# A change to a kernel

A Trainium2 kernel in Tile for eight cores. Each change is traced through the code before it is run; then its result is given, and at the end why.

## The inputs

From the reference program:

~~~python
D_MODEL = 2048
BATCH = 1
SEQ = 256
DEPTH = 2
N_A = DEPTH // 2
N_B = DEPTH - N_A
DIFF_HEADS = 16
DIFF_HEAD_DIM = D_MODEL // DIFF_HEADS // 2
DIFF_V_DIM = 2 * DIFF_HEAD_DIM
SB_HEADS = 16
SB_HEAD_DIM = D_MODEL // SB_HEADS
D_FF = -(-8 * D_MODEL // (3 * 256)) * 256
N_BUCKETS = 32
MAX_DISTANCE = 128
Q_BLOCK = 128
RMS_EPS = 1e-5
kernel_name = "yoco_diff_stickbreaking_trunk"
_drawn_inputs = setup_float32
def setup_float32(seed: int = 0) -> dict:
    key = jax.random.key(0)
    ks = jax.random.split(key, 20)
    D, F = D_MODEL, D_FF
    f32 = jnp.float32
    def w(k, shape, fan_in):
        return jax.random.normal(k, shape, f32) * (fan_in ** -0.5)
    def gain(k, shape):
        return 1.0 + 0.02 * jax.random.normal(k, shape, f32)
    return {
        "x": jax.random.normal(ks[0], (BATCH, SEQ, D), f32),
        "rel_bias": 0.5 * jax.random.normal(ks[1], (N_BUCKETS, DIFF_HEADS), f32),
        "attn_norm_g": gain(ks[2], (DEPTH, D)),
        "ffn_norm_g": gain(ks[3], (DEPTH, D)),
        "diff_w_qkv": w(ks[4], (N_A, D, 3 * D), D),
        "diff_w_o": w(ks[5], (N_A, D, D), D),
        "diff_lambda_q1": 0.1 * jax.random.normal(ks[6], (N_A, DIFF_HEAD_DIM), f32),
        "diff_lambda_k1": 0.1 * jax.random.normal(ks[7], (N_A, DIFF_HEAD_DIM), f32),
        "diff_lambda_q2": 0.1 * jax.random.normal(ks[8], (N_A, DIFF_HEAD_DIM), f32),
        "diff_lambda_k2": 0.1 * jax.random.normal(ks[9], (N_A, DIFF_HEAD_DIM), f32),
        "diff_subln_g": gain(ks[10], (N_A, DIFF_V_DIM)),
        "kv_norm_g": gain(ks[11], (D,)),
        "sb_w_kv": w(ks[12], (D, 2 * D), D),
        "sb_w_q": w(ks[13], (N_B, D, D), D),
        "sb_w_o": w(ks[14], (N_B, D, D), D),
        "ffn_w_gate": w(ks[15], (DEPTH, D, F), D),
        "ffn_w_up": w(ks[16], (DEPTH, D, F), D),
        "ffn_w_down": w(ks[17], (DEPTH, F, D), F),
        "final_norm_g": gain(ks[18], (D,)),
    }
def setup_float32(seed=0):
    import zlib
    import numpy as np
    out = dict(_drawn_inputs(seed))
    spreads = {}
    factors = {'ffn_norm_g': 3.427,
     'diff_lambda_q1': 2.866,
     'diff_lambda_k2': 8.0,
     'diff_subln_g': 3.328,
     'kv_norm_g': 18.65,
     'final_norm_g': 8.072}
    for name, (base, spread) in spreads.items():
        noise = np.random.default_rng([zlib.crc32(name.encode()), seed]).standard_normal(out[name].shape)
        drawn = base * np.exp(spread * noise) if base else spread * noise
        out[name] = __import__('jax').numpy.asarray(drawn.astype(out[name].dtype))
    for name, factor in factors.items():
        out[name] = (out[name] * factor).astype(out[name].dtype)
    return out
def setup_inputs():
    return {k: jnp.asarray(v).astype(jnp.bfloat16) for k, v in setup_float32(0).items()}
~~~

## The kernel

This version passes the check below.

~~~python
import math
import ml_dtypes
import numpy as np
import concourse.bass as bass
from concourse import mybir
AF = mybir.ActivationFunctionType
OP = mybir.AluOpType
AX = mybir.AxisListType
F32 = mybir.dt.float32
BF = mybir.dt.bfloat16
FH = mybir.dt.float16
ET = mybir.EngineType
MESH = ("core_a", "core_b", "hbm")
GROUPS = [list(range(8))]
EPS = 1e-5
SC = 2.0 ** -5
BIG = -1.0e30
N_BUCKETS = 32
MAX_DISTANCE = 128
def input_shard_spec():
    col3 = (None, None, MESH)
    return {
        "rel_bias": (None, MESH),
        "ffn_norm_g": (None, MESH),
        "final_norm_g": (MESH,),
        "diff_w_o": col3,
        "sb_w_q": col3,
        "sb_w_o": col3,
        "ffn_w_gate": col3,
        "ffn_w_up": col3,
    }
def _bucket(n):
    max_exact = N_BUCKETS // 2
    n = np.maximum(n, 0)
    nf = np.maximum(n, 1).astype(np.float32)
    large = max_exact + (
        np.log(nf / np.float32(max_exact)).astype(np.float32)
        / np.float32(math.log(MAX_DISTANCE / max_exact))
        * np.float32(N_BUCKETS - max_exact)
    ).astype(np.int32)
    large = np.minimum(large, N_BUCKETS - 1)
    return np.where(n < max_exact, n, large)
def _bias_table():
    rel = 255 - np.arange(384)
    tab = np.zeros((33, 384), np.float32)
    b = _bucket(rel)
    for i in range(384):
        if rel[i] >= 0:
            tab[b[i], i] = 1.0
        else:
            tab[32, i] = BIG
    return tab
def kernel(tc, ins, outs):
    nc = tc.nc
    x = ins["x"]
    out = outs[0]
    pid = nc.sync.partition_id()
    tabs = np.zeros((128, 3, 128), np.float32)
    tabs[:, 0, :] = np.eye(128)
    tabs[:, 1, :] = np.eye(128)[::-1]
    qi = np.arange(128)
    tabs[:, 2, :] = np.where(qi[None, :] < qi[:, None], 0.0, BIG)
    tabs_d = nc.inline_tensor(tabs.astype(ml_dtypes.bfloat16), name="tabs")
    bias_d = nc.inline_tensor(_bias_table().astype(ml_dtypes.bfloat16), name="bias_onehot")
    prev_dma = []
    window = [790000]
    def wload(dst, src):
        d = nc.sync.dma_start(out=dst, in_=src)
        ahead = 0
        for p, size in reversed(prev_dma):
            if ahead >= window[0]:
                tc.add_manual_dep(
                    d.ins,
                    p.ins.name,
                    mybir.DependencyInfo(mybir.DependencyClass.Sync, mybir.DependencyReason.DATA),
                    reason="bounded prefetch",
                )
                break
            ahead += size
        prev_dma.append((d, 2 * int(np.prod(dst.shape))))
        return d
    with (
        tc.tile_pool(name="const", bufs=1) as cp,
        tc.tile_pool(name="weights", bufs=1) as wp,
        tc.tile_pool(name="gather", bufs=1) as gp,
        tc.tile_pool(name="work", bufs=2) as kp,
        tc.tile_pool(name="dram", bufs=1, space=bass.MemoryType.DRAM) as dp,
        tc.tile_pool(name="psum", bufs=1, space=bass.MemoryType.PSUM) as pp,
        tc.manual_schedule(engines={ET.PE, ET.SP, ET.DVE, ET.Activation, ET.Pool}),
    ):
        og = [gp.tile([128, 8, 256], FH, name=f"og{t}") for t in range(2)]
        hg = [gp.tile([128, 8, 128], F32, name=f"hg{t}") for t in range(2)]
        stats = [gp.tile([128, 3, 8], F32, name=f"stats{t}") for t in range(2)]
        ag = [[gp.tile([128, 8, n, 128], FH, name=f"ag{i}{t}") for i, n in enumerate((2, 2, 2))] for t in range(2)]
        fg = [gp.tile([128, 8, 129], F32, name=f"fg{t}") for t in range(2)]
        parts = [ag[t][0][:].rearrange("p r n f -> p r (n f)") for t in range(2)]
        kvg = [fg[t][:, :, 0:128] for t in range(2)]
        early = wp.tile([128, 6, 2048], BF, name="early", tag="wd")
        xn = [early[:, t] for t in range(2)]
        xT = early[:, 2:4].rearrange("p a n -> p (a n)").bitcast(FH).rearrange("p (j n) -> p j n", j=16)
        junk = early[:, 4]
        shared = [b[:] for t in range(2) for b in (og[t], hg[t], stats[t], *ag[t], fg[t])]
        def load_xn(t):
            for hf in range(2):
                C = slice(hf * 1024, hf * 1024 + 1024)
                wload(xn[t][:, C], x[0, t * 128:(t + 1) * 128, C])
        tabs_b = cp.tile([128, 3, 128], BF, name="tabs_b")
        bias_b = cp.tile([33, 384], BF, name="bias_b")
        nc.gpsimd.dma_start(out=tabs_b[:], in_=tabs_d[:])
        nc.scalar.dma_start(out=bias_b[:], in_=bias_d[:])
        load_xn(0)
        grow = cp.tile([32, 128], BF, name="grow")
        grow2 = cp.tile([64, 128], BF, name="grow2")
        rb = cp.tile([33, 2], BF, name="rb")
        warm = cp.tile([128, 128], BF, name="warm")
        nc.vector.memset(warm[:], 1.0)
        nc.vector.memset(rb[:], 1.0)
        nc.vector.memset(grow[:], 0.0)
        nc.gpsimd.memset(grow2[:], 0.0)
        ag_ = ins["attn_norm_g"]
        fg_ = ins["ffn_norm_g"]
        nc.scalar.dma_start(out=rb[0:32, :], in_=ins["rel_bias"][:, :])
        nc.scalar.dma_start(out=grow[0:16, :], in_=ag_[0].rearrange("(a b) -> a b", b=128))
        w_qkv = ins["diff_w_qkv"][0].rearrange("(j p) n -> p j n", p=128)
        wqkv0 = [wp.tile([128, 16, 256], BF, name=f"wqkv0_{i}") for i in range(3)]
        def load_cols(w, src, off, n):
            st = 16 // n
            for q in range(n):
                js = slice(q * st, (q + 1) * st)
                wload(w[:, js, :], src[:, js, off])
        def load_qkv(i):
            load_cols(wqkv0[i], w_qkv, bass.ds(pid * 256 + 2048 * i, 256), 2)
        xs = cp.tile([128, 2, 256], BF, name="xs")
        lamv = cp.tile([128, 4, 64], BF, name="lamv")
        gfin = cp.tile([128, 256], BF, name="gfin")
        load_qkv(1)
        load_qkv(0)
        load_qkv(2)
        load_xn(1)
        wload(xs[:], x[0].rearrange("(t p) n -> p t n", p=128)[:, :, bass.ds(pid * 256, 256)])
        for i, n in enumerate(("q1", "k1", "q2", "k2")):
            nc.gpsimd.dma_start(out=lamv[:, i, :], in_=ins[f"diff_lambda_{n}"][:, :].to_broadcast([128, 64]))
        def late_loads():
            rows = lambda ap: ap.rearrange("(a b) -> a b", b=128)
            nc.gpsimd.dma_start(out=grow2[0:2, :], in_=rows(fg_[0]))
            nc.gpsimd.dma_start(out=grow2[2:4, :], in_=rows(fg_[1]))
            nc.gpsimd.dma_start(out=grow2[4:5, :], in_=ins["diff_subln_g"][:, :])
            nc.gpsimd.dma_start(out=grow2[5:21, :], in_=rows(ins["kv_norm_g"][:]))
            nc.gpsimd.dma_start(out=grow2[21:37, :], in_=rows(ag_[1]))
        full = slice(0, 256)
        def load_o(src, name, tag):
            w = wp.tile([128, 16, 256], BF, name=name, tag=tag)
            load_cols(w, src[0].rearrange("(j p) n -> p j n", p=128), full, 4)
            return w
        wg1 = wp.tile([128, 16, 768], BF, name="wg1")
        wg2 = wp.tile([128, 16, 640], BF, name="wg2")
        def load_gu(layer):
            g = ins["ffn_w_gate"][layer].rearrange("(j p) n -> p j n", p=128)
            u = ins["ffn_w_up"][layer].rearrange("(j p) n -> p j n", p=128)
            for w, d0, src, lo, hi, n in (
                (wg2, 0, u, 0, 256, 4),
                (wg1, 0, g, 0, 320, 4),
                (wg2, 256, g, 320, 704, 8),
                (wg1, 320, u, 256, 704, 8),
            ):
                load_cols(w[:, :, d0:d0 + hi - lo], src, slice(lo, hi), n)
        def load_down0():
            d = ins["ffn_w_down"][0]
            for C in (slice(0, 1024), slice(1024, 2048)):
                for lo, hi, i in ((0, 256, 0), (320, 448, 2), (256, 320, 5), (448, 704, 3)):
                    for k in range(max(1, (hi - lo) // 128)):
                        n = min(128, hi - lo)
                        wload(wdl[0:n, i + k, C], d[bass.ds(pid * 704 + lo + 128 * k, n), C])
        def load_down1(after):
            prev_dma.append((after, window[0]))
            d = ins["ffn_w_down"][1].rearrange("(r f) n -> r f n", r=8)
            mine = bass.ds(pid * 256, 256)
            dx = ins["ffn_w_down"][1].rearrange("(s e f) n -> e f s n", e=2, f=704)
            for lo, hi, i in ((0, 256, 0), (320, 448, 2), (448, 704, 3)):
                n = (hi - lo) // 128
                for r in range(8):
                    wload(wd[:, r, i:i + n], d[r, lo:hi, mine].rearrange("(i p) n -> p i n", p=128))
                if i == 2:
                    for e in range(2):
                        wload(wdx[e * 64:(e + 1) * 64], dx[e, 256:320, :, mine])
        wo0 = load_o(ins["diff_w_o"], "wo0", "wo0")
        window[0] = 600000
        load_gu(0)
        def load_l1():
            w_kv = ins["sb_w_kv"][:, :].rearrange("(j p) n -> p j n", p=128)
            wk1 = wp.tile([128, 16, 256], BF, name="wk1", tag="wqkv0_1")
            wv1 = wp.tile([128, 16, 256], BF, name="wv1", tag="wqkv0_2")
            load_cols(wk1, w_kv, bass.ds(pid * 256, 256), 4)
            wq1 = load_o(ins["sb_w_q"], "wq1", "wqkv0_0")
            load_cols(wv1, w_kv, bass.ds(pid * 256 + 2048, 256), 4)
            return wk1, wv1, wq1
        identb, flipb, maskb = tabs_b[:, 0, :], tabs_b[:, 1, :], tabs_b[:, 2, :]
        identf_t = cp.tile([128, 128], F32, name="identf")
        identf = identf_t[:]
        identh_t = cp.tile([128, 128], FH, name="identh")
        identh = identh_t[:]
        onesb = cp.tile([128, 1], BF, name="onesb")
        nc.vector.memset(onesb[:], 1.0)
        mhalf = cp.tile([128, 4], F32, name="mhalf")
        nc.vector.memset(mhalf[:], -0.5)
        zer = cp.tile([128, 256], F32, name="zer")
        nc.gpsimd.memset(zer[:], 0.0)
        hv, sq, rgs = [None, None], [None, None], [None, None]
        qz = cp.tile([128, 2, 2, 2, 128], FH, name="qz")
        nc.vector.memset(qz[:], 0.0)
        actl = [cp.tile([128, 6, 128], FH, name=f"actl{t}") for t in range(2)]
        asx = [cp.tile([128, 2, 128], FH, name=f"asx{t}") for t in range(2)]
        for t in range(2):
            nc.gpsimd.memset(asx[t][:], 0.0)
            nc.gpsimd.memset(actl[t][64:128, 5, :], 0.0)
        kT = cp.tile([128, 2, 256], FH, name="kT")
        vN = [cp.tile([128, 256], FH, name=f"vN{t}") for t in range(2)]
        kT1 = cp.tile([128, 2, 256], FH, name="kT1")
        qT1 = cp.tile([128, 2, 256], FH, name="qT1")
        vN1 = [cp.tile([128, 256], FH, name=f"vN1{t}") for t in range(2)]
        gcol = cp.tile([128, 64], F32, name="gcol")
        hank = cp.tile([128, 2, 256], BF, name="hank")
        nlam = cp.tile([128, 1], F32, name="nlam")
        def mmt():
            return pp.tile([128, 512], F32, name="mm", tag="mm", bufs=3)
        def tpt(dt, n):
            return pp.tile([128, n], dt, name="tp", tag="tp", bufs=2)
        def sct():
            return pp.tile([128, 512], F32, name="sc", tag="sc", bufs=2)
        def avt():
            return av_bank[:, 0:256]
        av_bank = pp.tile([128, 512], F32, name="av_bank")
        wmp = av_bank[:, 256:384]
        def setup_small():
            ps = tpt(BF, 32)
            nc.tensor.transpose(ps[:], grow[:], identb[0:32, 0:32])
            nc.vector.tensor_scalar_mul(gcol[:, 0:16], ps[:, 0:16], SC)
        def setup_g2():
            ps = tpt(BF, 64)
            nc.tensor.transpose(ps[:], grow2[:], identb[0:64, 0:64])
            nc.scalar.activation(gcol[:, 16:20], ps[:, 0:4], AF.Copy, scale=SC)
            nc.scalar.activation(gcol[:, 20:21], ps[:, 4:5], AF.Copy, scale=0.8)
            nc.scalar.copy(gcol[:, 21:53], ps[:, 5:37])
        def setup_bias():
            ps = mmt()
            nc.tensor.matmul(ps[0:2, 0:384], lhsT=rb[:], rhs=bias_b[:], start=True, stop=True)
            cb = cp.tile([2, 384], BF, name="cb")
            nc.vector.tensor_copy(cb[:], ps[0:2, 0:384])
            for m in range(2):
                row = cb[m:m + 1, 0:256]
                src = bass.AP(tensor=row.tensor, offset=row.offset, ap=[list(row.ap[0]), [1, 128], [1, 256]])
                nc.gpsimd.dma_start(out=hank[:, m, :], in_=src)
        def warmup(n):
            for _ in range(n):
                nc.tensor.matmul(wmp, lhsT=warm[:], rhs=warm[:], start=True, stop=True)
        def setup_lam():
            lp = cp.tile([128, 2, 64], F32, name="lp")
            nc.gpsimd.tensor_tensor(lp[:, 0, :], lamv[:, 0, :], lamv[:, 1, :], op=OP.mult)
            nc.gpsimd.tensor_tensor(lp[:, 1, :], lamv[:, 2, :], lamv[:, 3, :], op=OP.mult)
            ls = cp.tile([128, 2], F32, name="ls")
            for i in range(2):
                nc.scalar.activation(lp[:, i, :], lp[:, i, :], AF.Copy, accum_out=ls[:, i:i + 1])
            le = cp.tile([128, 2], F32, name="le")
            nc.scalar.activation(le[:], ls[:], AF.Exp)
            lam_init = 0.8 - 0.6 * math.exp(-0.3 * 0)
            nc.gpsimd.tensor_tensor(nlam[:], le[:, 1:2], le[:, 0:1], op=OP.subtract)
            nc.gpsimd.tensor_scalar(nlam[:], nlam[:], -lam_init, None, op0=OP.add)
        def rsqrt(ss, eps, name, n=1):
            r = kp.tile([128, n], F32, name=f"r{name}", tag=f"r{name}")
            if eps is not None:
                nc.gpsimd.tensor_scalar(ss, ss, eps, None, op0=OP.add)
            nc.gpsimd.tensor_tensor(r[:], ss, mhalf[:, 0:n], op=OP.pow)
            return r
        def bcast(r, name):
            ps = tpt(F32, 128)
            nc.tensor.matmul(ps[:], lhsT=r[:, 0:1].to_broadcast([128, 128]), rhs=identf, start=True, stop=True)
            rbc = kp.tile([128, 128], F32, name=f"rbc{name}", tag="rbc", bufs=4)
            nc.scalar.copy(rbc[:], ps[:])
            return rbc
        def bc2(ap, n):
            return ap.unsqueeze(1).to_broadcast([ap.shape[0], n, ap.shape[1]])
        def pair(ap):
            return ap.rearrange("p (a b) -> p a b", a=2)
        class Link:
            def __init__(self, cc):
                self.cc, self.n = cc, 0
            def send(self, dst, src, pat="R p f -> S p R f"):
                sem = self.cc.sems[self.n]
                self.n += 1
                inc = self.cc.remote_dma_broadcast_einops(dst, src, remote_sem=sem, repeat=pat)
                self.cc.wait_inc(sem, inc, acquire=[dst])
            def exchange(self, dst, src):
                sem = self.cc.sems[self.n]
                self.n += 1
                inc = self.cc.remote_dma_broadcast_einops(dst, src, remote_sem=sem, rearrange="R p S f -> S p R f")
                self.cc.wait_inc(sem, inc, acquire=[dst])
        link = [None]
        def send(*a):
            link[0].send(*a)
        def proj_T(w, rhs_of, ps, n=1, mid=None):
            st = 16 // n
            for q in range(n):
                for m in range(2):
                    for j in range(q * st, (q + 1) * st):
                        nc.tensor.matmul(
                            ps[:, m * 128:(m + 1) * 128],
                            lhsT=w[:, j, m * 128:(m + 1) * 128],
                            rhs=rhs_of(j),
                            start=j == 0 and m == 0,
                            stop=j == 15 and m == 1,
                        )
                    if mid and m == 0 and q == n - 1:
                        mid()
        def proj_N(w, lhs_of, ps, mid=None):
            for j in range(16):
                if mid and j == 8:
                    mid()
                nc.tensor.matmul(ps[:, 0:256], lhsT=lhs_of(j), rhs=w[:, j, :], start=j == 0, stop=j == 15)
        rx, rxb = [None, None], [None, None]
        def xpose(t, groups, on_act=()):
            T = slice(t * 128, (t + 1) * 128)
            for q in groups:
                ps = tpt(BF, 512)
                for i in range(4):
                    j = q * 4 + i
                    nc.tensor.transpose(ps[:, i * 128:(i + 1) * 128], xn[t][:, j * 128:(j + 1) * 128], identb)
                if q in on_act:
                    for i in range(4):
                        j = q * 4 + i
                        nc.scalar.activation(
                            xT[:, j, T], ps[:, i * 128:(i + 1) * 128], AF.Copy, scale=gcol[:, j:j + 1]
                        )
                else:
                    nc.vector.tensor_tensor(
                        xT[:, q * 4:q * 4 + 4, T],
                        ps[:].rearrange("p (a b) -> p a b", a=4),
                        gcol[:, q * 4:q * 4 + 4].unsqueeze(2).to_broadcast([128, 4, 128]),
                        op=OP.mult,
                    )
                if t == 0 and q < 3:
                    warmup(2)
        def xstat(t):
            ss = kp.tile([128, 2], F32, name="ssx")
            sc = 2048.0 ** -0.5 / 32.0
            nc.scalar.activation(junk[:, 0:1024], xn[t][:, 0:1024], AF.Square, scale=sc, accum_out=ss[:, 0:1])
            if t == 0:
                nc.scalar.activation(junk[:, 1024:], xn[t][:, 1024:], AF.Square, scale=sc, accum_out=ss[:, 1:2])
            else:
                nc.vector.tensor_tensor_reduce(
                    junk[:, 1024:2048], xn[t][:, 1024:2048], xn[t][:, 1024:2048], sc * sc, 0.0,
                    OP.mult, OP.add, ss[:, 1:2],
                )
            s1 = kp.tile([128, 1], F32, name="ssx1")
            nc.gpsimd.tensor_scalar(s1[:], ss[:, 0:1], ss[:, 1:2], EPS / 1024.0, op0=OP.add, op1=OP.add)
            rx[t] = rsqrt(s1[:], None, f"x{t}")
        def resid():
            for t in range(2):
                ps = tpt(BF, 256)
                for c in range(2):
                    nc.tensor.transpose(ps[:, c * 128:(c + 1) * 128], xs[:, t, c * 128:(c + 1) * 128], identb)
                hv[t] = kp.tile([128, 2, 128], F32, name=f"hTx{t}", tag=f"hT{t}", bufs=2)
                nc.scalar.copy(hv[t][:], pair(ps[:]))
        def gained(t, g0):
            rg = kp.tile([128, 2, 128], F32, name=f"rg{t}", tag=f"rg{t}", bufs=1)
            for c in range(2):
                nc.scalar.activation(rg[:, c, :], hv[t][:, c, :], AF.Copy, scale=gcol[:, g0 + c:g0 + c + 1])
            rgs[t] = rg
        kq = {}
        def k0_mm(t, mid=None):
            kq["k"] = mmt()
            proj_T(wqkv0[1], lambda j: xT[:, j, t * 128:(t + 1) * 128], kq["k"], 2 - t, mid)
        def k0_out(t):
            rxb[t] = bcast(rx[t], f"x{t}")
            nc.vector.tensor_tensor(
                kT[:, :, t * 128:(t + 1) * 128], pair(kq["k"][:, 0:256]), bc2(rxb[t][:], 2), op=OP.mult
            )
        def q0_mm(t, mid=None):
            kq["q"] = mmt()
            proj_T(wqkv0[0], lambda j: xT[:, j, t * 128:(t + 1) * 128], kq["q"], 2 - t, mid)
        def q0_out(t):
            ps = kq["q"]
            for s in range(2):
                P = slice(64 * s, 64 * s + 64)
                nc.vector.scalar_tensor_tensor(
                    qz[P, t, :, s, :], pair(ps[P, 0:256]), 0.125, bc2(rxb[t][P, :], 2), op0=OP.mult, op1=OP.mult
                )
        def v0(t):
            ps = mmt()
            proj_N(wqkv0[2], lambda j: xT[:, j, t * 128:(t + 1) * 128], ps)
            nc.scalar.activation(vN[t][:], ps[:, 0:256], AF.Copy, scale=rx[t][:])
        a_sb = [[None, None], [None, None]]
        pend = {}
        def scores0_a(t):
            n = 128 * (t + 1)
            vs, es = [], []
            for m in range(2):
                ps = sct()
                v = ps[:].rearrange("p (s k) -> p s k", s=2)[:, :, 0:n]
                vs.append(v)
                for s in range(2):
                    nc.tensor.matmul(v[:, s, :], lhsT=flipb, rhs=hank[:, m, 256 - n:256], start=True, stop=False)
                    nc.tensor.matmul(v[:, s, :], lhsT=qz[:, t, m, s, :], rhs=kT[:, m, 0:n], start=False, stop=True)
                nmx = kp.tile([128, 2], F32, name="nmx")
                nc.vector.reduce_max(nmx[:], v, axis=AX.X, negate=True)
                e = kp.tile([128, 2, 256], F32, name="esm")
                sm = kp.tile([128, 2], F32, name="sm")
                for s in range(2):
                    nc.scalar.activation(
                        e[:, s, 0:n], v[:, s, :], AF.Exp, bias=nmx[:, s:s + 1], accum_out=sm[:, s:s + 1]
                    )
                es.append((e, sm))
            pend["s", t] = es
        def scores0_b(t):
            n = 128 * (t + 1)
            es = kp.tile([128, 2], F32, name="eps_s")
            for m in range(2):
                e, sm = pend["s", t][m]
                rs = kp.tile([128, 2], F32, name="rs")
                nc.vector.reciprocal(rs[:, 0:1], sm[:, 1:2])
                nc.vector.scalar_tensor_tensor(
                    rs[:, 1:2], rs[:, 0:1], sm[:, 0:1], nlam[:], op0=OP.mult, op1=OP.mult
                )
                a = kp.tile([128, 256], FH, name="a_sb", tag="a_sb", bufs=4)
                nc.vector.scalar_tensor_tensor(
                    a[:, 0:n], e[:, 1, 0:n], rs[:, 1:2], e[:, 0, 0:n], op0=OP.mult, op1=OP.add
                )
                nc.gpsimd.tensor_scalar(
                    es[:, m:m + 1], sm[:, 0:1], sm[:, 0:1], EPS, op0=OP.mult, op1=OP.mult
                )
                a_sb[t][m] = a
            pend["e", t] = es
        def transpose_a(t, m):
            aT = kp.tile([128, 2, 128], FH, name="aT", tag="aT", bufs=3)
            ps = tpt(FH, 256)
            for kb in range(t + 1):
                nc.tensor.transpose(
                    ps[:, kb * 128:(kb + 1) * 128], a_sb[t][m][:, kb * 128:(kb + 1) * 128], identh
                )
            nc.scalar.copy(aT[:, 0:t + 1, :], ps[:, 0:128 * (t + 1)].rearrange("p (a b) -> p a b", b=128))
            return aT
        def av0_t(t, fill=0):
            aTs = pend["aT", t] = []
            for m in range(2):
                aTs.append(transpose_a(t, m))
                warmup(fill)
        def av0_m(t):
            aTs = pend["aT", t]
            ps = avt()
            ss = kp.tile([128, 2], F32, name="sso")
            junk = kp.tile([128, 2, 128], BF, name="junko")
            for m in range(2):
                M = slice(m * 128, (m + 1) * 128)
                for kb in range(t + 1):
                    nc.tensor.matmul(
                        ps[:, M], lhsT=aTs[m][:, kb, :], rhs=vN[kb][:, M], start=kb == 0, stop=kb == t
                    )
            for m in range(2):
                M = slice(m * 128, (m + 1) * 128)
                nc.scalar.activation(junk[:, m, :], ps[:, M], AF.Square, scale=128.0 ** -0.5, accum_out=ss[:, m:m + 1])
            nc.gpsimd.tensor_tensor(ss[:], ss[:], pend["e", t][:], op=OP.add)
            pend["o", t] = (ps, rsqrt(ss[:], None, f"o{t}", n=2))
        def av0_b(t):
            ps, r = pend["o", t]
            on = kp.tile([128, 256], FH, name="on")
            pt = tpt(FH, 256)
            for m in range(2):
                M = slice(m * 128, (m + 1) * 128)
                nc.vector.tensor_scalar_mul(on[:, M], ps[:, M], r[:, m:m + 1])
                nc.tensor.transpose(pt[:, M], on[:, M], identh)
            osend = kp.tile([128, 256], FH, name="osend", tag="osend")
            nc.scalar.activation(osend[:], pt[:], AF.Copy, scale=gcol[:, 20:21])
            send(og[t][:], osend[:])
        def square_h(hT):
            sq = kp.tile([128, 2, 128], BF, name="sq")
            nc.scalar.activation(sq[:], hT[:], AF.Square, scale=2048.0 ** -0.5 / 32.0)
            return sq
        def send_stat(t, i, sq):
            st = tpt(F32, 4)
            for c in range(2):
                nc.tensor.matmul(st[:, 0:1], lhsT=sq[:, c, :], rhs=onesb[:], start=c == 0, stop=c == 1)
            sm = kp.tile([128, 1], F32, name="stat", tag="stat", bufs=3)
            nc.scalar.copy(sm[:], st[:, 0:1])
            send(stats[t][:, i, :], sm[:], "R p o -> S p (R o)")
        def recv_r(hs, name):
            ss = kp.tile([128, 1], F32, name="ssr")
            j8 = kp.tile([128, 8], F32, name="j8")
            nc.scalar.activation(j8[:], hs, AF.Copy, bias=EPS / 8192.0, accum_out=ss[:])
            return rsqrt(ss[:], None, name)
        def hcol(g, j):
            return g[:, j // 2, (j % 2) * 64:(j % 2) * 64 + 64].bitcast(FH)
        def new_msg(t):
            m = kp.tile([128, 128], F32, name=f"msg{t}", tag=f"msg{t}")
            return m, m[:].bitcast(FH)
        def oproj(t, w, g0, name, mid=None):
            ps = mmt()
            proj_T(w, lambda j: og[t][:, j // 2, (j % 2) * 128:(j % 2) * 128 + 128], ps, 1, mid)
            mw, msg = new_msg(t)
            for c in range(2):
                C = slice(c * 128, (c + 1) * 128)
                nc.vector.scalar_tensor_tensor(
                    msg[:, C], ps[:, C], gcol[:, g0 + c:g0 + c + 1], rgs[t][:, c, :], op0=OP.mult, op1=OP.add
                )
            send(hg[t][:], mw[:])
            hT = kp.tile([128, 2, 128], F32, name=f"hT{name}", tag=f"hT{t}", bufs=2)
            nc.vector.tensor_tensor(hT[:], pair(ps[:, 0:256]), hv[t][:], op=OP.add)
            hv[t] = hT
            sq[t] = square_h(hT)
        last_mm = [None]
        def ffn_in(t, si, pb, st, hooks={}, defer=False):
            ps = mmt()
            if pb == 0:
                slots = [wg1[:, :, 0:128], wg1[:, :, 128:256], wg2[:, :, 0:128], wg2[:, :, 128:256]]
            elif pb == 1:
                slots = [wg2[:, :, 256:384], wg1[:, :, 384:512], wg1[:, :, 256:384]]
            else:
                slots = [wg2[:, :, 384:512], wg2[:, :, 512:640], wg1[:, :, 512:640], wg1[:, :, 640:768]]
            for i, sl in enumerate(slots):
                for j in range(16):
                    last_mm[0] = nc.tensor.matmul(
                        ps[:, i * 128:(i + 1) * 128], lhsT=sl[:, j], rhs=hcol(hg[t], j), start=j == 0, stop=j == 15
                    )
                if pb == 0 and i == 3:
                    st["r"] = recv_r(stats[t][:, si, :], f"f{t}")
                if i in hooks:
                    hooks[i]()
                if pb == 0 and i == 3 and not defer:
                    ffn_r(t, st)
            if defer:
                return lambda: (ffn_r(t, st), ffn_act(t, si, pb, st, ps))
            ffn_act(t, si, pb, st, ps)
        def ffn_rest(t, si, st, hooks):
            p1, p2 = mmt(), mmt()
            order = (
                (p1, 0, wg2[:, :, 256:384]),
                (p2, 0, wg2[:, :, 384:512]),
                (p2, 1, wg2[:, :, 512:640]),
                (p1, 1, wg1[:, :, 384:512]),
                (p1, 2, wg1[:, :, 256:384]),
                (p2, 2, wg1[:, :, 512:640]),
                (p2, 3, wg1[:, :, 640:768]),
            )
            for n, (ps, i, sl) in enumerate(order):
                for j in range(16):
                    nc.tensor.matmul(
                        ps[:, i * 128:(i + 1) * 128], lhsT=sl[:, j], rhs=hcol(hg[t], j), start=j == 0, stop=j == 15
                    )
                if n in hooks:
                    hooks[n]()
                if n == 4:
                    ffn_act(t, si, 1, st, p1)
            ffn_act(t, si, 2, st, p2)
        def ffn_r(t, st):
            st["rbc"] = bcast(st["r"], f"f{t}")
        def ffn_act(t, si, pb, st, ps):
            rbc = st["rbc"]
            p3 = ps[:].rearrange("p (s b) -> p s b", b=128)
            def swiglu(items):
                v = []
                for g, u, dst, P, n, tg in items:
                    z = kp.tile([128, 2, 128], F32, name="z" + tg, tag="za")
                    th = kp.tile([128, 2, 128], F32, name="th" + tg, tag="tha")
                    uu = kp.tile([128, 2, 128], F32, name="uu" + tg, tag="uua")
                    v.append((z[0:P, 0:n, :], th[0:P, 0:n, :], uu[0:P, 0:n, :]))
                    nc.vector.tensor_tensor(v[-1][0], g, bc2(rbc[0:P, :], n), op=OP.mult)
                    nc.scalar.activation(v[-1][1], v[-1][0], AF.Tanh, scale=0.5)
                for (g, u, dst, P, n, tg), (zz, tt, uv) in zip(items, v):
                    ub = rbc[0:P, :] if P == 128 else rbc[64:128, :]
                    nc.vector.scalar_tensor_tensor(uv, u, 0.5 * SC, bc2(ub, n), op0=OP.mult, op1=OP.mult)
                for (g, u, dst, P, n, tg), (zz, tt, uv) in zip(items, v):
                    nc.vector.scalar_tensor_tensor(zz, tt, 1.0, zz, op0=OP.add, op1=OP.mult)
                for (g, u, dst, P, n, tg), (zz, tt, uv) in zip(items, v):
                    nc.vector.tensor_tensor(dst, zz, uv, op=OP.mult)
            pat = "R p i f -> S p R i f"
            if si == 0:
                a = actl[t]
                if pb != 1:
                    i = 0 if pb == 0 else 3
                    swiglu([(p3[:, 0:2, :], p3[:, 2:4, :], a[:, i:i + 2, :], 128, 2, "a")])
                else:
                    swiglu([
                        (p3[:, 0:1, :], p3[:, 1:2, :], a[:, 2:3, :], 128, 1, "b"),
                        (p3[0:64, 2:3, :], p3[64:128, 2:3, :], a[0:64, 5:6, :], 64, 1, "c"),
                    ])
            elif pb != 1:
                asend = kp.tile([128, 2, 128], FH, name="asend", tag="asend", bufs=2)
                swiglu([(p3[:, 0:2, :], p3[:, 2:4, :], asend[:], 128, 2, "a")])
                send(ag[t][pb][:], asend[:], pat)
            else:
                asend = asx[t]
                swiglu([
                    (p3[:, 0:1, :], p3[:, 1:2, :], asend[:, 0:1, :], 128, 1, "b"),
                    (p3[0:64, 2:3, :], p3[64:128, 2:3, :], asend[0:64, 1:2, :], 64, 1, "c"),
                ])
                send(ag[t][1][:], asend[:], pat)
        def tail_shift(t):
            v = ag[t][1][:, :, 1, :].rearrange("p (s e) f -> p s e f", e=2)
            nc.vector.tensor_copy(v[64:128, :, 0, :], v[0:64, :, 1, :])
        def act_tiles(t):
            for pb, lst in ((0, (0, 1)), (1, (2,)), (2, (3, 4))):
                for r in range(8):
                    for n, i in enumerate(lst):
                        yield ag[t][pb][:, r, n, :], wd[:, r, i, :]
                if pb == 1:
                    for s in range(4):
                        yield ag[t][1][:, 2 * s, 1, :], wdx[:, s, :]
        def scaled(t):
            hs = kp.tile([128, 256], F32, name=f"hs{t}", tag=f"rg{t}", bufs=1)
            nc.scalar.activation(hs[:], hv[t][:].rearrange("p a b -> p (a b)"), AF.Copy, scale=SC)
            rgs[t] = hs
        def down_rows(t, hook=None):
            part = og[t]
            flat = part[:].rearrange("p s f -> p (s f)")
            for h in range(2):
                if h and hook:
                    hook()
                pss = [mmt(), mmt()]
                for ki, ks in enumerate(((0, 1), (2, 5), (3, 4))):
                    for b in range(2):
                        for q in range(4):
                            f = 8 * h + 4 * b + q
                            for i in ks:
                                nc.tensor.matmul(
                                    pss[b][:, q * 128:(q + 1) * 128],
                                    lhsT=wdl[:, i, f * 128:(f + 1) * 128],
                                    rhs=actl[t][:, i, :],
                                    start=q == 0 and i == 0,
                                    stop=q == 3 and i == 4,
                                )
                        if ki == 2:
                            B = slice((2 * h + b) * 512, (2 * h + b + 1) * 512)
                            if b:
                                nc.vector.tensor_copy(flat[:, B], pss[b][:])
                            else:
                                nc.scalar.copy(flat[:, B], pss[b][:])
            link[0].exchange(parts[t], part[:])
        def reduce_h(t, name):
            p = parts[t]
            s1 = kp.tile([128, 4, 256], FH, name="red1", bufs=1)
            nc.vector.tensor_tensor(s1[:], p[:, 0:4, :], p[:, 4:8, :], op=OP.add)
            s2 = kp.tile([128, 2, 256], FH, name="red2", bufs=1)
            nc.vector.tensor_tensor(s2[:], s1[:, 0:2, :], s1[:, 2:4, :], op=OP.add)
            s3 = kp.tile([128, 256], F32, name="red3", bufs=1)
            nc.vector.tensor_tensor(s3[:], s2[:, 0, :], s2[:, 1, :], op=OP.add)
            mw, msg = new_msg(t)
            nc.vector.tensor_tensor(msg, s3[:], rgs[t][:], op=OP.add)
            send(kvg[t], mw[:])
            return lambda: reduced(t, name, s3)
        def reduced(t, name, s3):
            h2 = kp.tile([128, 2, 128], F32, name=f"hT{name}", tag=f"hT{t}", bufs=2)
            nc.vector.scalar_tensor_tensor(h2[:], pair(s3[:]), 1.0 / SC, hv[t][:], op0=OP.mult, op1=OP.add)
            hv[t] = h2
            sq[t] = square_h(h2)
        def gain_w(w, g0, js):
            for j in js:
                if j % 3 != 2:
                    nc.vector.tensor_scalar_mul(w[:, j, :].bitcast(FH), w[:, j, :], gcol[:, g0 + j:g0 + j + 1])
                else:
                    nc.scalar.activation(
                        w[:, j, :].bitcast(FH), w[:, j, :], AF.Copy, scale=gcol[:, g0 + j:g0 + j + 1]
                    )
        st1 = [{}, {}]
        def k1_mm(t, mid=None):
            st1[t]["k"] = mmt()
            proj_T(wk1.bitcast(FH), lambda j: hcol(kvg[t], j), st1[t]["k"], 1, mid)
        def q1_mm(t, mid=None):
            st1[t]["q"] = mmt()
            proj_T(wq1.bitcast(FH), lambda j: hcol(kvg[t], j), st1[t]["q"], 1, mid)
        def kq1_r(t):
            st1[t]["r"] = recv_r(stats[t][:, 1, :], f"a{t}")
        def kq1_bc(t):
            st1[t]["rbc"] = bcast(st1[t]["r"], f"a{t}")
        def k1_out(t):
            T = slice(t * 128, (t + 1) * 128)
            rbc = st1[t]["rbc"]
            nc.vector.tensor_tensor(kT1[:, :, T], pair(st1[t]["k"][:, 0:256]), bc2(rbc[:], 2), op=OP.mult)
        def q1_out(t):
            T = slice(t * 128, (t + 1) * 128)
            rbc = st1[t]["rbc"]
            nc.vector.scalar_tensor_tensor(
                qT1[:, :, T], pair(st1[t]["q"][:, 0:256]), 128 ** -0.5, bc2(rbc[:], 2), op0=OP.mult, op1=OP.mult
            )
        def v1(t, mid=None):
            ps = mmt()
            proj_N(wv1.bitcast(FH), lambda j: hcol(kvg[t], j), ps, mid)
            nc.scalar.activation(vN1[t][:], ps[:, 0:256], AF.Copy, scale=st1[t]["r"][:])
        def scores1(t):
            n = 128 * (t + 1)
            oms = []
            for m in range(2):
                ps = sct()
                nc.tensor.matmul(
                    ps[:, 0:n], lhsT=qT1[:, m, t * 128:(t + 1) * 128], rhs=kT1[:, m, 0:n], start=True, stop=False
                )
                nc.tensor.matmul(ps[:, n - 128:n], lhsT=identb, rhs=maskb, start=False, stop=True)
                om = kp.tile([128, 256], F32, name="om", tag="esm")
                nc.scalar.activation(om[:, 0:n], ps[:, 0:n], AF.Sigmoid, scale=-1.0)
                oms.append(om)
            for m in range(2):
                om = oms[m]
                cum = kp.tile([128, 257], F32, name="cum")
                nc.gpsimd.memset(cum[:, n:n + 1], 1.0)
                nc.vector.tensor_tensor_scan(
                    cum[:, 0:n][:, ::-1], om[:, 0:n][:, ::-1], zer[:, 0:n], 1.0, op0=OP.mult, op1=OP.add
                )
                a = kp.tile([128, 256], FH, name="a_sb", tag="a_sb", bufs=4)
                nc.vector.tensor_tensor(a[:, 0:n], cum[:, 1:n + 1], cum[:, 0:n], op=OP.subtract)
                a_sb[t][m] = a
        def av1_t(t):
            pend["aT1", t] = [transpose_a(t, m) for m in range(2)]
        def av1_m(t):
            aTs = pend["aT1", t]
            ps = avt()
            for m in range(2):
                M = slice(m * 128, (m + 1) * 128)
                for kb in range(t + 1):
                    nc.tensor.matmul(
                        ps[:, M], lhsT=vN1[kb][:, M], rhs=aTs[m][:, kb, :], start=kb == 0, stop=kb == t
                    )
            osend = kp.tile([128, 256], FH, name="osend", tag="osend")
            nc.scalar.copy(osend[:], ps[:])
            send(og[t][:], osend[:])
        hs16 = [None, None]
        def final_resid(t):
            hs16[t] = kp.tile([128, 2, 128], FH, name=f"hsf{t}", tag=f"hsf{t}", bufs=1)
            nc.gpsimd.tensor_scalar(hs16[t][:], hv[t][:], SC, None, op0=OP.mult)
        def down_final(t):
            ps = mmt()
            for c in range(2):
                nc.tensor.matmul(
                    ps[:, c * 128:(c + 1) * 128], lhsT=hs16[t][:, c, :], rhs=identh, start=c == 0, stop=False
                )
            for k, (a, ww) in enumerate(act_tiles(t)):
                nc.tensor.matmul(ps[:, 0:256], lhsT=a, rhs=ww, start=False, stop=k == 43)
            msg_w = kp.tile([128, 129], F32, name="msgf", tag="msgf")
            msg = msg_w[:].bitcast(FH)
            junk = kp.tile([128, 256], BF, name="junkf", tag="tha")
            nc.scalar.activation(
                junk[:], ps[:, 0:256], AF.Square, scale=2048.0 ** -0.5 / 32.0 / SC, accum_out=msg_w[:, 128:129]
            )
            nc.vector.tensor_tensor(msg[:, 0:256], ps[:, 0:256], gfin[:], op=OP.mult)
            send(fg[t][:], msg_w[:])
        def finish(t):
            r = recv_r(fg[t][:, :, 128:129].rearrange("p r o -> p (r o)"), f"z{t}")
            of = og[t][:].bitcast(BF)
            for i in range(4):
                R = slice(2 * i, 2 * i + 2)
                nc.vector.tensor_scalar_mul(of[:, R, :], fg[t][:, R, 0:128].bitcast(FH), r[:])
                eng = nc.scalar if t == 1 and i % 2 else nc.sync
                eng.dma_start(
                    out=out[0, t * 128:(t + 1) * 128, i * 512:(i + 1) * 512].rearrange("p (r f) -> p r f", r=2),
                    in_=of[:, R, :],
                )
        with tc.collective(replica_groups=GROUPS, shared_outs=shared, sems=26) as cc:
            link[0] = Link(cc)
            warmup(34)
            setup_bias()
            nc.gpsimd.tensor_copy(identf, identb)
            nc.gpsimd.tensor_copy(identh, identb)
            setup_small()
            warmup(4)
            xstat(0)
            xpose(0, range(4))
            setup_lam()
            k0_mm(0)
            k0_out(0)
            late_loads()
            q0_mm(0)
            q0_out(0)
            scores0_a(0)
            scores0_b(0)
            v0(0)
            setup_g2()
            warmup(4)
            av0_t(0, 2)
            xpose(1, (0, 1))
            av0_m(0)
            xpose(1, (2, 3), (3,))
            warmup(6)
            av0_b(0)
            xstat(1)
            k0_mm(1)
            resid()
            gained(0, 16)
            q0_mm(1)
            k0_out(1)
            q0_out(1)
            oproj(0, wo0, 16, "a1")
            scores0_a(1)
            v0(1)
            scores0_b(1)
            wdl = wp.tile([128, 6, 2048], BF, name="wdl", tag="wd")
            load_down0()
            window[0] = 400000
            wk1, wv1, wq1 = load_l1()
            send_stat(0, 0, sq[0])
            gained(1, 16)
            st = [{}, {}]
            post = ffn_in(0, 0, 0, st[0], {1: lambda: av0_t(1), 2: lambda: av0_m(1)}, True)
            ffn_rest(0, 0, st[0], {0: lambda: (post(), nc.gpsimd.memset(wdl[64:128, 5, :], 0.0)), 2: lambda: av0_b(1)})
            oproj(1, wo0, 16, "b1")
            wo1 = load_o(ins["sb_w_o"], "wo1", "wo0")
            scaled(0)
            scaled(1)
            down_rows(0, lambda: send_stat(1, 0, sq[1]))
            gain_w(wk1, 21, range(0, 16))
            ffn_in(1, 0, 0, st[1])
            reduce_h(0, "a2")()
            gain_w(wq1, 37, range(0, 16))
            ffn_in(1, 0, 1, st[1])
            ffn_in(1, 0, 2, st[1], {1: lambda: send_stat(0, 1, sq[0])})
            load_gu(1)
            gained(0, 18)
            nc.scalar.activation(mhalf[:, 2:3], mhalf[:, 0:1], AF.Sigmoid)
            down_rows(1, lambda: (kq1_r(0), gain_w(wv1, 21, range(0, 16))))
            kq1_bc(0)
            k1_mm(0)
            k1_out(0)
            q1_mm(0)
            more = reduce_h(1, "b2")
            q1_out(0)
            v1(0, lambda: scores1(0))
            more()
            warmup(4)
            av1_t(0)
            k1_mm(1, lambda: (send_stat(1, 1, sq[1]), av1_m(0)))
            gained(1, 18)
            kq1_r(1)
            q1_mm(1)
            oproj(0, wo1, 18, "a3")
            kq1_bc(1)
            k1_out(1)
            q1_out(1)
            v1(1)
            scores1(1)
            st = [{}, {}]
            ffn_in(0, 2, 0, st[0], {0: lambda: send_stat(0, 2, sq[0]), 2: lambda: av1_t(1), 3: lambda: av1_m(1)})
            nc.gpsimd.dma_start(
                out=gfin[:], in_=ins["final_norm_g"][:].rearrange("(a b) -> a b", a=1).to_broadcast([128, 256])
            )
            final_resid(0)
            ffn_in(0, 2, 1, st[0], {2: lambda: oproj(1, wo1, 18, "b3")})
            ffn_in(0, 2, 2, st[0], {2: lambda: send_stat(1, 2, sq[1])})
            final_resid(1)
            wd = wp.tile([128, 8, 5, 256], BF, name="wd", tag="wd")
            wdx = wp.tile([128, 4, 256], BF, name="wdx")
            load_down1(last_mm[0])
            ffn_in(1, 2, 0, st[1])
            ffn_in(1, 2, 1, st[1])
            tail_shift(0)
            ffn_in(1, 2, 2, st[1])
            down_final(0)
            tail_shift(1)
            down_final(1)
            finish(0)
            finish(1)
~~~

## The check

Each version is built for the chip and then run in the instruction-level simulator with its race detector on. The run must end, and the outputs must be finite and agree with the reference within bounds. A version can fail by a data race, a semaphore race, a deadlock, NaN or inf, wrong values, a read of memory that it has not written, or a refusal by the build. The simulator fills memory that was never written with NaN and refuses most reads of bytes that still belong to an earlier tile. Tile gives a tile its slot at its first write; tiles of one tag take their slots in the order in which the code first writes them, while other ready work may be reordered; a deadlock over slots is found when the kernel is built. The race detector takes semaphore waits and drains, with what follows from them, as order. Queue order serves between TensorE's matmuls and transposes, except in the row-tile case below; on another engine it does not order a compute instruction's write after an earlier compute instruction's read, whatever the distance. It also counts as data races, when nothing orders them, two engines on one PSUM bank and 32-partition quadrant, reads included; two matmuls from different row tiles of one tiling mode into one bank and quadrant; and two Pool instructions in which different Q7 cores both read or both write the same 16 partitions, the cores being counted from each operand's start partition. A wait on an engine's compute instruction covers its earlier compute instructions. Most reads of SBUF or PSUM bytes last written under another tensor's name are refused, padding included.

## Change 1, to the kernel above

~~~diff
--- before.py
+++ after.py
@@ -131,7 +131,7 @@
         def load_qkv(i):
             load_cols(wqkv0[i], w_qkv, bass.ds(pid * 256 + 2048 * i, 256), 2)
         xs = cp.tile([128, 2, 256], BF, name="xs")
-        lamv = cp.tile([128, 4, 64], BF, name="lamv")
+        lamv = cp.tile([1, 4, 64], BF, name="lamv")
         gfin = cp.tile([128, 256], BF, name="gfin")
         load_qkv(1)
         load_qkv(0)
@@ -139,7 +139,7 @@
         load_xn(1)
         wload(xs[:], x[0].rearrange("(t p) n -> p t n", p=128)[:, :, bass.ds(pid * 256, 256)])
         for i, n in enumerate(("q1", "k1", "q2", "k2")):
-            nc.gpsimd.dma_start(out=lamv[:, i, :], in_=ins[f"diff_lambda_{n}"][:, :].to_broadcast([128, 64]))
+            nc.gpsimd.dma_start(out=lamv[:, i, :], in_=ins[f"diff_lambda_{n}"][:, :])
         def late_loads():
             rows = lambda ap: ap.rearrange("(a b) -> a b", b=128)
             nc.gpsimd.dma_start(out=grow2[0:2, :], in_=rows(fg_[0]))
@@ -201,6 +201,8 @@
         identh = identh_t[:]
         onesb = cp.tile([128, 1], BF, name="onesb")
         nc.vector.memset(onesb[:], 1.0)
+        onesf = cp.tile([1, 128], F32, name="onesf")
+        nc.vector.memset(onesf[:], 1.0)
         mhalf = cp.tile([128, 4], F32, name="mhalf")
         nc.vector.memset(mhalf[:], -0.5)
         zer = cp.tile([128, 256], F32, name="zer")
@@ -254,17 +256,23 @@
             for _ in range(n):
                 nc.tensor.matmul(wmp, lhsT=warm[:], rhs=warm[:], start=True, stop=True)
         def setup_lam():
-            lp = cp.tile([128, 2, 64], F32, name="lp")
+            lp = cp.tile([1, 2, 64], F32, name="lp")
             nc.gpsimd.tensor_tensor(lp[:, 0, :], lamv[:, 0, :], lamv[:, 1, :], op=OP.mult)
             nc.gpsimd.tensor_tensor(lp[:, 1, :], lamv[:, 2, :], lamv[:, 3, :], op=OP.mult)
-            ls = cp.tile([128, 2], F32, name="ls")
+            ls = cp.tile([1, 2], F32, name="ls")
             for i in range(2):
                 nc.scalar.activation(lp[:, i, :], lp[:, i, :], AF.Copy, accum_out=ls[:, i:i + 1])
-            le = cp.tile([128, 2], F32, name="le")
+            le = cp.tile([1, 2], F32, name="le")
             nc.scalar.activation(le[:], ls[:], AF.Exp)
+            nl = cp.tile([1, 1], F32, name="nl")
             lam_init = 0.8 - 0.6 * math.exp(-0.3 * 0)
-            nc.gpsimd.tensor_tensor(nlam[:], le[:, 1:2], le[:, 0:1], op=OP.subtract)
-            nc.gpsimd.tensor_scalar(nlam[:], nlam[:], -lam_init, None, op0=OP.add)
+            nc.gpsimd.tensor_tensor(nl[:], le[:, 1:2], le[:, 0:1], op=OP.subtract)
+            nc.gpsimd.tensor_scalar(nl[:], nl[:], -lam_init, None, op0=OP.add)
+            return nl
+        def bcast_lam(nl):
+            ps = tpt(F32, 4)
+            nc.tensor.matmul(ps[:, 0:1], lhsT=onesf[:], rhs=nl[:], start=True, stop=True)
+            nc.scalar.copy(nlam[:], ps[:, 0:1])
         def rsqrt(ss, eps, name, n=1):
             r = kp.tile([128, n], F32, name=f"r{name}", tag=f"r{name}")
             if eps is not None:
@@ -534,10 +542,10 @@
                 (p1, 0, wg2[:, :, 256:384]),
                 (p2, 0, wg2[:, :, 384:512]),
                 (p2, 1, wg2[:, :, 512:640]),
+                (p2, 2, wg1[:, :, 512:640]),
+                (p2, 3, wg1[:, :, 640:768]),
                 (p1, 1, wg1[:, :, 384:512]),
                 (p1, 2, wg1[:, :, 256:384]),
-                (p2, 2, wg1[:, :, 512:640]),
-                (p2, 3, wg1[:, :, 640:768]),
             )
             for n, (ps, i, sl) in enumerate(order):
                 for j in range(16):
@@ -547,8 +555,8 @@
                 if n in hooks:
                     hooks[n]()
                 if n == 4:
-                    ffn_act(t, si, 1, st, p1)
-            ffn_act(t, si, 2, st, p2)
+                    ffn_act(t, si, 2, st, p2)
+            ffn_act(t, si, 1, st, p1)
         def ffn_r(t, st):
             st["rbc"] = bcast(st["r"], f"f{t}")
         def ffn_act(t, si, pb, st, ps):
@@ -614,7 +622,7 @@
                 if h and hook:
                     hook()
                 pss = [mmt(), mmt()]
-                for ki, ks in enumerate(((0, 1), (2, 5), (3, 4))):
+                for ki, ks in enumerate(((0, 1), (3, 4), (2, 5))):
                     for b in range(2):
                         for q in range(4):
                             f = 8 * h + 4 * b + q
@@ -624,7 +632,7 @@
                                     lhsT=wdl[:, i, f * 128:(f + 1) * 128],
                                     rhs=actl[t][:, i, :],
                                     start=q == 0 and i == 0,
-                                    stop=q == 3 and i == 4,
+                                    stop=q == 3 and i == 5,
                                 )
                         if ki == 2:
                             B = slice((2 * h + b) * 512, (2 * h + b + 1) * 512)
@@ -731,14 +739,16 @@
                 )
             for k, (a, ww) in enumerate(act_tiles(t)):
                 nc.tensor.matmul(ps[:, 0:256], lhsT=a, rhs=ww, start=False, stop=k == 43)
-            msg_w = kp.tile([128, 129], F32, name="msgf", tag="msgf")
-            msg = msg_w[:].bitcast(FH)
+            return ps
+        def final_send(t, ps):
+            msg = kp.tile([128, 258], FH, name="msgf", tag="msgf")
+            nc.vector.tensor_tensor(msg[:, 0:256], ps[:, 0:256], gfin[:], op=OP.mult)
             junk = kp.tile([128, 256], BF, name="junkf", tag="tha")
             nc.scalar.activation(
-                junk[:], ps[:, 0:256], AF.Square, scale=2048.0 ** -0.5 / 32.0 / SC, accum_out=msg_w[:, 128:129]
+                junk[:], ps[:, 0:256], AF.Square, scale=2048.0 ** -0.5 / 32.0 / SC,
+                accum_out=msg[:, 256:258].bitcast(F32),
             )
-            nc.vector.tensor_tensor(msg[:, 0:256], ps[:, 0:256], gfin[:], op=OP.mult)
-            send(fg[t][:], msg_w[:])
+            send(fg[t][:], msg[:].bitcast(F32))
         def finish(t):
             r = recv_r(fg[t][:, :, 128:129].rearrange("p r o -> p (r o)"), f"z{t}")
             of = og[t][:].bitcast(BF)
@@ -760,23 +770,23 @@
             warmup(4)
             xstat(0)
             xpose(0, range(4))
-            setup_lam()
+            nl = setup_lam()
             k0_mm(0)
             k0_out(0)
             late_loads()
             q0_mm(0)
             q0_out(0)
+            bcast_lam(nl)
             scores0_a(0)
             scores0_b(0)
             v0(0)
+            av0_t(0, 3)
+            av0_m(0)
             setup_g2()
-            warmup(4)
-            av0_t(0, 2)
             xpose(1, (0, 1))
-            av0_m(0)
+            warmup(8)
+            av0_b(0)
             xpose(1, (2, 3), (3,))
-            warmup(6)
-            av0_b(0)
             xstat(1)
             k0_mm(1)
             resid()
@@ -806,8 +816,7 @@
             ffn_in(1, 0, 0, st[1])
             reduce_h(0, "a2")()
             gain_w(wq1, 37, range(0, 16))
-            ffn_in(1, 0, 1, st[1])
-            ffn_in(1, 0, 2, st[1], {1: lambda: send_stat(0, 1, sq[0])})
+            ffn_rest(1, 0, st[1], {4: lambda: send_stat(0, 1, sq[0])})
             load_gu(1)
             gained(0, 18)
             nc.scalar.activation(mhalf[:, 2:3], mhalf[:, 0:1], AF.Sigmoid)
@@ -825,11 +834,10 @@
             k1_mm(1, lambda: (send_stat(1, 1, sq[1]), av1_m(0)))
             gained(1, 18)
             kq1_r(1)
-            q1_mm(1)
-            oproj(0, wo1, 18, "a3")
-            kq1_bc(1)
+            q1_mm(1, lambda: kq1_bc(1))
             k1_out(1)
             q1_out(1)
+            oproj(0, wo1, 18, "a3")
             v1(1)
             scores1(1)
             st = [{}, {}]
@@ -848,8 +856,9 @@
             ffn_in(1, 2, 1, st[1])
             tail_shift(0)
             ffn_in(1, 2, 2, st[1])
-            down_final(0)
+            final_send(0, down_final(0))
             tail_shift(1)
-            down_final(1)
+            ps1 = down_final(1)
             finish(0)
+            final_send(1, ps1)
             finish(1)
~~~

### Trace

1. The hunks in order.
 - `lamv` becomes [1, 4, 64], and its four Pool-queue DMAs load one row each.
 - `onesf` [1, 128] F32 is new, with a VectorE memset.
 - `setup_lam` works on one partition (`lp`, `ls`, `le`, new `nl`) and returns `nl`. `bcast_lam` does a K=1 matmul into a `tp` slot and an ACT copy to `nlam`.
 - `ffn_rest` finishes `p2` before `p1`, and the two `ffn_act` calls swap.
 - `down_rows` goes (0,1), (3,4), (2,5), with the stop at i == 5.
 - `down_final` returns `ps`. `final_send` builds `msgf` as FH [128, 258].
 - In the main order, `av0_m(0)`, `setup_g2`, `xpose` and `warmup` are shuffled; `ffn_rest(1, ...)` replaces two `ffn_in` calls; `oproj(0, wo1)` moves after `q1_out(1)`; `kq1_bc(1)` becomes a mid hook; `finish(0)` comes before `final_send(1)`.

2. Lambda shapes. The source is (1, 64) since N_A = 1, and `lamv[:, i, :]` is [1, 64]. `lp`, `ls`, `le` and `nl` all sit on partition 0, so each Pool operand starts at 0 and the same Q7 core serves it. Writers of `nl`: the subtract, then the in-place add, both Pool, ordered by Tile. Only `bcast_lam` reads it, after both.

3. The matmul: `lhsT=onesf[:]` is [1, 128] and `rhs=nl[:]` is [1, 1], both F32, giving [128, 1] = 1.0 × nl in every partition, with `start=True, stop=True`. The output is F32 in PSUM, and ACT may read PSUM. `nlam` is written in full by `nc.scalar.copy(nlam[:], ps[:, 0:1])` before `scores0_b(0)` reads it. The K=1 operands start at partition 0, so row tile 0 is used, like `grow`'s K=32 transpose; `tp` slots share no bank with other live tiles. PE waits here for DMA → Pool → ACT → Pool, none of which waits on `q0_mm` or later PE work. No cycle.

4. Space. Growth is `onesf` 512 B plus `nl` padded to 32 B. Is the total near 208 KiB = 212992 B?
 - Weights: 24576 (wd) + 3·8192 + 8192 + 24576 + 20480 + 2048 = 104448.
 - Gather: 2·(4096 + 4096 + 96 + 12288 + 4128) = 49408.
 - Const, new names included: about 20704.
 - Work: `rbc` 2048, `hT` 4096, `rg` 2048, ten `r` tags 640, small statistics 672, `esm` 2048, `a_sb` 2048, `aT` 1536, `junko`/`on`/`osend`/`sq` 4096, `msg` 2048, `za`/`tha`/`uua` 6144, `asend` 1024, `red` 4096, `cum` 2112, `hsf` 1024, `msgf` 1088 = 36768.
 - Sum: 211328, which leaves 1664 B. `msgf` stays 516 B before padding (258 × 2 = 129 × 4). It fits. PSUM keeps 3 + 2 + 2 + 1 = 8 banks.

5. `av_bank`. `warmup` writes columns 256:384 with `start=True`, which clears the bank's written bits, and `av0_m` uses 0:256. Could a clear break an open group? For t=0, kb is only 0, so each group starts and stops in one matmul, and no warmup falls inside `av0_m`. Three engines do meet on this bank: `warmup(8)` writes after ACT's two Squares and before VectorE's `on` reads. All are accesses of the one tile `av_bank`, and Tile serializes same-bank pairs of two engines within a tensor. The data columns are untouched.

6. `setup_g2` moved. It writes `gcol[:, 16:53]`. The first readers are `gcol[:, 20:21]` in `av0_b(0)` and `gained(0, 16)`, both still later, while `xpose` reads only 0:16, set by `setup_small`. `late_loads` has already been traced. The `tp` sequence is now lam, `aT` twice, g2, `xpose` twice, `pt`, `xpose` twice; each slot's reader is an ACT or VectorE instruction traced before the PE instruction that needs the slot two tiles later. `pt` waits for `on`, which waits for Pool's `pow` and earlier VectorE work only.

7. `ffn_rest`. Trips n=0..6: p1/0, p2/0, p2/1, p2/2, p2/3, p1/1, p1/2. At n=4 all four `p2` columns are done, so `ffn_act(.., 2, ..)` reads complete groups; `p1` completes at n=6. Each 128-column group closes before the next opens in its bank, so a `start` clears only bits of finished groups. For t=0, `post()` at n=0 sets `rbc` and frees the deferred tile. For t=1, `ffn_in(1, 0, 0, st[1])` without defer sets `rbc`. The `mm` tag holds at most three.

8. `ffn_rest(1)`: hook 4 exists, so `send_stat(0, 1, sq[0])` runs once, with `sq[0]` set by `reduce_h(0, "a2")()` above. The total sends remain 2+4+6+2+2+2+6+2 = 26, matching `sems=26`; all cores trace the same order, so indices agree.

9. `down_rows`. Bank `pss[b]`: the first matmul is q=0, i=0 with start; later columns find their bits clear and overwrite, then add. The last is ki=2, q=3, i=5 with stop. The evacuation stays under `ki == 2`, after it for each b. The unused half of i=5 is zeroed in both operands: `actl[t][64:128, 5, :]` and `wdl[64:128, 5, :]` have memsets. `actl` 2 and 5 are written by `ffn_act(.., 1, ..)` before `down_rows` reads them.

10. `kq1_bc(1)` inside `q1_mm(1)`: `kq1_r(1)` precedes it, and the bcast goes to a `tp` bank, so q's accumulating bank keeps its bits. The stats it waits for are sent in `k1_mm(1)`'s mid hook on every core, before any core waits. `k1_out(1)` and `q1_out(1)` then read `rbc`, after both products.

11. `oproj(0, wo1)` later: does a remote `hg[0]` write catch a core still reading the old one? The sender needs `og[0]` from every core, which each sends after its layer-0 FFN matmuls; the move only delays it. `mm` holds k, q and oproj; `v1(1)` reuses k's slot after `k1_out(1)`. `ffn_in(0, 2, ...)` still follows.

12. `final_send`. VectorE writes columns 0:256; ACT writes `msg[:, 256:258].bitcast(F32)` at byte 512, 4-byte aligned, one F32. All 516 bytes are written under one name before the send, and the receiver reads column 128 as F32, the same bytes. The two engines read one `mm` tile, so Tile orders them.

13. `finish(0)` before `final_send(1)`: it waits for every core's `fg[0]`, sent by `final_send(0)` ahead of any such wait. `ps1` stays in its slot, with no later `mm` request. `og[0]`'s last readers are long done, in `oproj(0, wo1)`. No cycle.

14. Weighing: no place led to a failure. The riskiest access is `warmup(8)` on `av_bank` between its ACT and VectorE readers, closed by `wmp = av_bank[:, 256:384]` lying in the same tracked tile. The 1664 B space margin is the remaining doubt. The forecast is a pass.

Verdict before the run: it passes the check (chance of passing: 87 in 100).

### Result

The version was refused by the build.

~~~text
ValueError: Not enough space for pool "work" with 37.90625 kb per partition, max_allocated=0 in MemoryType.SB. There was 37.375 kb per partition left
Pool allocated at kernel.py:102
~~~

## Trying a fix

The message says pool `work` needs 37.90625 kb, 38816 B, and 37.375 kb, 38272 B, are left: 544 B short. Step 4 books 2048 B for `esm`, but `e` is [128, 2, 256] F32, 2048 B a buffer, with two buffers: 4096 B. That raises its 36768 to 38816. The change leaves `work` as large as before. It adds to `const` the 512 B of `onesf` and 32 B for `nl`, exactly the shortage; `lamv`, `lp`, `ls` and `le` save nothing on one partition, since a tile's bytes are reserved on all. A repair must free 544 B. Both new tiles can go: `nl` can be broadcast as `lhsT` against the 1.0 in `identf[0:1, 0:1]`, as `bcast` does, and `ls` is free after the `Exp`.

~~~diff
--- before.py
+++ after.py
@@ -202,6 +202,4 @@
         onesb = cp.tile([128, 1], BF, name="onesb")
         nc.vector.memset(onesb[:], 1.0)
-        onesf = cp.tile([1, 128], F32, name="onesf")
-        nc.vector.memset(onesf[:], 1.0)
         mhalf = cp.tile([128, 4], F32, name="mhalf")
         nc.vector.memset(mhalf[:], -0.5)
@@ -265,12 +263,13 @@
             le = cp.tile([1, 2], F32, name="le")
             nc.scalar.activation(le[:], ls[:], AF.Exp)
-            nl = cp.tile([1, 1], F32, name="nl")
             lam_init = 0.8 - 0.6 * math.exp(-0.3 * 0)
-            nc.gpsimd.tensor_tensor(nl[:], le[:, 1:2], le[:, 0:1], op=OP.subtract)
-            nc.gpsimd.tensor_scalar(nl[:], nl[:], -lam_init, None, op0=OP.add)
-            return nl
+            nc.gpsimd.tensor_tensor(ls[:, 0:1], le[:, 1:2], le[:, 0:1], op=OP.subtract)
+            nc.gpsimd.tensor_scalar(ls[:, 0:1], ls[:, 0:1], -lam_init, None, op0=OP.add)
+            return ls
         def bcast_lam(nl):
             ps = tpt(F32, 4)
-            nc.tensor.matmul(ps[:, 0:1], lhsT=onesf[:], rhs=nl[:], start=True, stop=True)
+            nc.tensor.matmul(
+                ps[:, 0:1], lhsT=nl[:, 0:1].to_broadcast([1, 128]), rhs=identf[0:1, 0:1], start=True, stop=True
+            )
             nc.scalar.copy(nlam[:], ps[:, 0:1])
         def rsqrt(ss, eps, name, n=1):
~~~

Without the 544 B, 38816 B are left for a pool of 38816 B, the fit of the passing kernel, with no byte to spare. The product is 1.0 times `nl[:, 0:1]` in all 128 partitions. `identf` is written before `setup_lam`, and the Pool write to `ls` follows the `Exp` that read it. The new risks are the one-row broadcast operand and a fault in the reordered main sequence that the build refusal hid. The order of slots and sends reads as sound, so a pass is likely. Chance of passing: 84 in 100.

The patched version passed the check.

The run confirms that 544 B were enough and that the one-row broadcast operand and the reordered sequence pass; the patched version was not run on a chip. The patch cures the fault for the check: both added tiles are gone, and the one-partition lambda with its matmul broadcast stays. It gives up no part of the change. The run did not test the change's hunks one by one.

## Why change 1 failed

The message gives the first rule: the `work` pool must fit in what the other pools leave. That a one-row tile is still reserved on every partition is a rule of the allocator, and the shortage of exactly 512 + 32 B agrees with it. What protected these lines before the change was an exact fit: without the growth of `const`, the space left equals what `work` needs, so the first kernel filled it with nothing to spare. `msgf` is 516 B in both forms.

On a chip. The build refuses this version, so no program exists and nothing reaches a chip.

The trace in hindsight. Step 4 went wrong, at the tag `esm`. Its figure of 2048 for two buffers is the size of `om = kp.tile([128, 256], F32, name="om", tag="esm")`, but a tag's slot is as large as its largest tile, and `e` shares the tag.

With the missing 2048 B the total becomes 213376 B, 384 B over the step's own limit of 212992 B, so the refusal was visible before the run.

The other pool sums of the step, 104448, 49408 and 20704, agree with the message if the limit is 212832 B. That is 160 B below 208 KiB, a figure the Trainium skill gives as approximate on its page "SBUF — State Buffer". "It fits" rested on an exact limit and an unchecked tag. Step 14 carries the same fault: the margin of 1664 B did not exist, and step 4 was the place that led to a failure.

Step 6 says that `on` waits for Pool's `pow` and earlier VectorE work "only". By step 5 it also waits for TensorE's earlier `warmup(8)` on `av_bank`, which closes no cycle and has no part in the refusal.

To carry over. When a change adds tiles to a nearly full SBUF, size each tag by the largest tile that uses it and remember that a one-partition tile costs its full bytes per partition. Treat 208 KiB as approximate.
